# RWKV-7 mixer: triangular systems regrouped by head half instead of time half, both inversions moved ahead of the recurrence, PSUM banks re-dealt for the value projection

A Trainium2 kernel in Tile, reviewed for correctness before it was run.

## The reference

~~~python
import math
import jax, jax.numpy as jnp
from jax import lax
import numpy as np
D_MODEL = 1024
BATCH = 1
SEQ = 512
DEPTH = 2
N_MIXERS = 2
D_FF = ((8 * D_MODEL // 3 + 127) // 128) * 128
HALF_STEP = 0.5
RMS_EPS = 1e-6
MASK_VALUE = -1e30
NSA_HEAD_DIM = 64
NSA_HEADS = D_MODEL // NSA_HEAD_DIM
NSA_KV_HEADS = NSA_HEADS // 4
NSA_GROUP = NSA_HEADS // NSA_KV_HEADS
CMP_BLOCK = 32
CMP_STRIDE = 16
CMP_HIDDEN = NSA_HEAD_DIM
SEL_BLOCK = 64
N_SELECT = 16
WINDOW = 512
Q_BLOCK = 32
FORCED_SCORE = 1e4
NSA_IN = NSA_HEADS * NSA_HEAD_DIM + 6 * NSA_KV_HEADS * NSA_HEAD_DIM + 3 * NSA_HEADS
RWKV_HEAD_DIM = 64
RWKV_HEADS = D_MODEL // RWKV_HEAD_DIM
DECAY_LORA = max(32, int(round(1.8 * D_MODEL ** 0.5 / 32)) * 32)
AAA_LORA = max(32, int(round(1.8 * D_MODEL ** 0.5 / 32)) * 32)
GATE_LORA = max(32, int(round(0.6 * D_MODEL ** 0.8 / 32)) * 32)
GN_EPS = 64e-5
RWKV_IN = 3 * D_MODEL + DECAY_LORA + AAA_LORA + GATE_LORA
kernel_name = 'hybrid_nsa_rwkv7_macaron_sandwich'
def rms_norm(x, g):
    xf = x.astype(jnp.float32)
    y = xf * lax.rsqrt(jnp.mean(xf * xf, axis=-1, keepdims=True) + RMS_EPS)
    return (y * g.astype(jnp.float32)).astype(x.dtype)
def swiglu(x, w_gu, w_down):
    gate, up = jnp.split(x @ w_gu, 2, axis=-1)
    return (jax.nn.silu(gate) * up) @ w_down
def alibi_slopes(n_heads):
    return 2.0 ** (-8.0 * jnp.arange(1, n_heads + 1, dtype=jnp.float32) / n_heads)
def masked_softmax(scores, mask):
    p = jax.nn.softmax(jnp.where(mask, scores, MASK_VALUE), axis=-1)
    return jnp.where(mask, p, 0.0)
def nsa_mixer(u, w_in, pe_k, w_ck1, w_ck2, pe_v, w_cv1, w_cv2, w_out):
    B, S, _ = u.shape
    H, HK, G, HD = NSA_HEADS, NSA_KV_HEADS, NSA_GROUP, NSA_HEAD_DIM
    KV = HK * HD
    f32 = jnp.float32
    proj = u @ w_in
    cuts = [H * HD + i * KV for i in range(7)]
    q, kc, vc, ks, vs, kw, vw, gl = jnp.split(proj, cuts, axis=-1)
    q = (q * HD ** -0.5).reshape(B, S, HK, G, HD)
    kc, vc, ks, vs, kw, vw = [t.reshape(B, S, HK, HD) for t in (kc, vc, ks, vs, kw, vw)]
    gates = jax.nn.sigmoid(gl.astype(f32)).astype(u.dtype).reshape(B, S, HK, G, 3)
    n_cmp = (S - CMP_BLOCK) // CMP_STRIDE + 1
    cmp_idx = np.arange(n_cmp)[:, None] * CMP_STRIDE + np.arange(CMP_BLOCK)[None, :]
    def compress(t, pe, w1, w2):
        blocks = t[:, cmp_idx] + pe[None, None, :, None, :]
        hid = jax.nn.silu(jnp.einsum('bnlgd,ldc->bngc', blocks, w1))
        return jnp.einsum('bngc,cd->bngd', hid, w2)
    k_cmp = compress(kc, pe_k, w_ck1, w_ck2)
    v_cmp = compress(vc, pe_v, w_cv1, w_cv2)
    cmp_end = jnp.asarray(cmp_idx[:, -1], jnp.int32)
    n_sel = S // SEL_BLOCK
    k_top = min(N_SELECT, n_sel)
    cs = np.arange(n_cmp) * CMP_STRIDE
    bs = np.arange(n_sel) * SEL_BLOCK
    overlap = np.clip(np.minimum(cs[:, None] + CMP_BLOCK, bs[None, :] + SEL_BLOCK)
                      - np.maximum(cs[:, None], bs[None, :]), 0, None)
    cmp_to_sel = jnp.asarray(overlap / CMP_BLOCK, jnp.float32)
    k_blocks = ks.reshape(B, n_sel, SEL_BLOCK, HK, HD).transpose(0, 3, 1, 2, 4)
    v_blocks = vs.reshape(B, n_sel, SEL_BLOCK, HK, HD).transpose(0, 3, 1, 2, 4)
    gather_blocks = jax.vmap(jax.vmap(lambda blk, idx: blk[idx]))
    sel_ids = jnp.arange(n_sel)
    kw_pad = jnp.pad(kw, ((0, 0), (WINDOW, 0), (0, 0), (0, 0)))
    vw_pad = jnp.pad(vw, ((0, 0), (WINDOW, 0), (0, 0), (0, 0)))
    slopes = alibi_slopes(H).reshape(HK, G)[None, :, :, None, None]
    def query_block(qi):
        t0 = qi * Q_BLOCK
        tpos = t0 + jnp.arange(Q_BLOCK)
        qb = lax.dynamic_slice_in_dim(q, t0, Q_BLOCK, axis=1)
        gb = lax.dynamic_slice_in_dim(gates, t0, Q_BLOCK, axis=1)
        dist_c = tpos[:, None] - cmp_end[None, :]
        s_c = jnp.einsum('bqgrd,bngd->bgrqn', qb, k_cmp).astype(f32) - slopes * dist_c.astype(f32)
        p_c = masked_softmax(s_c, dist_c >= 0)
        o_c = jnp.einsum('bgrqn,bngd->bqgrd', p_c.astype(u.dtype), v_cmp)
        imp = jnp.einsum('bgrqn,ns->bgqs', p_c, cmp_to_sel)
        cur = (tpos // SEL_BLOCK)[:, None]
        forced = (sel_ids == 0) | (sel_ids == cur) | (sel_ids == cur - 1)
        visible = sel_ids * SEL_BLOCK <= tpos[:, None]
        imp = jnp.where(forced, FORCED_SCORE, jnp.where(visible, imp, -1.0))
        _, top = lax.top_k(imp, k_top)
        M = k_top * SEL_BLOCK
        k_g = gather_blocks(k_blocks, top).reshape(B, HK, Q_BLOCK, M, HD)
        v_g = gather_blocks(v_blocks, top).reshape(B, HK, Q_BLOCK, M, HD)
        spos = (top[..., None] * SEL_BLOCK + jnp.arange(SEL_BLOCK)).reshape(B, HK, Q_BLOCK, M)
        dist_s = (tpos[:, None] - spos)[:, :, None]
        s_s = jnp.einsum('bqgrd,bgqmd->bgrqm', qb, k_g).astype(f32) - slopes * dist_s.astype(f32)
        p_s = masked_softmax(s_s, dist_s >= 0)
        o_s = jnp.einsum('bgrqm,bgqmd->bqgrd', p_s.astype(u.dtype), v_g)
        kwb = lax.dynamic_slice_in_dim(kw_pad, t0, Q_BLOCK + WINDOW, axis=1)
        vwb = lax.dynamic_slice_in_dim(vw_pad, t0, Q_BLOCK + WINDOW, axis=1)
        wpos = t0 - WINDOW + jnp.arange(Q_BLOCK + WINDOW)
        dist_w = tpos[:, None] - wpos[None, :]
        mask_w = (dist_w >= 0) & (dist_w < WINDOW) & (wpos >= 0)[None, :]
        s_w = jnp.einsum('bqgrd,bkgd->bgrqk', qb, kwb).astype(f32) - slopes * dist_w.astype(f32)
        p_w = masked_softmax(s_w, mask_w)
        o_w = jnp.einsum('bgrqk,bkgd->bqgrd', p_w.astype(u.dtype), vwb)
        return gb[..., 0:1] * o_c + gb[..., 1:2] * o_s + gb[..., 2:3] * o_w
    out = lax.map(query_block, jnp.arange(S // Q_BLOCK))
    out = jnp.moveaxis(out, 0, 1).reshape(B, S, H * HD)
    return out @ w_out
def rwkv7_mixer(u, mu, w_in, w0, w_w2, a0, w_a2, w_g2, k_k, k_a, r_k, gn_w, gn_b, w_out):
    B, S, D = u.shape
    H, N = RWKV_HEADS, RWKV_HEAD_DIM
    f32 = jnp.float32
    xx = jnp.pad(u, ((0, 0), (1, 0), (0, 0)))[:, :-1] - u
    offs = np.cumsum((0, D, D, D, DECAY_LORA, AAA_LORA, GATE_LORA))
    def proj(i):
        return (u + xx * mu[i]) @ w_in[:, int(offs[i]):int(offs[i + 1])]
    r, k, v = proj(0), proj(1), proj(2)
    w = -jax.nn.softplus(-(w0 + jnp.tanh(proj(3)) @ w_w2).astype(f32)) - 0.5
    a = jax.nn.sigmoid((a0 + proj(4) @ w_a2).astype(f32))
    g = jax.nn.sigmoid(proj(5)) @ w_g2
    heads = lambda t: t.reshape(B, S, H, N)
    kk = heads((k * k_k).astype(f32))
    kk = kk / jnp.maximum(jnp.linalg.norm(kk, axis=-1, keepdims=True), 1e-12)
    k_mod = k.astype(f32) * (1.0 + (a - 1.0) * k_a.astype(f32))
    decay = jnp.exp(-jnp.exp(w))
    r_h, k_h, v_h = heads(r.astype(f32)), heads(k_mod), heads(v.astype(f32))
    a_h, w_h = heads(a), heads(decay)
    tm = lambda t: jnp.moveaxis(t, 1, 0)
    def step(state, inp):
        r_t, w_t, k_t, v_t, kk_t, a_t = inp
        sa = jnp.einsum('bhvk,bhk->bhv', state, -kk_t)
        state = (state * w_t[:, :, None, :] + sa[..., None] * (kk_t * a_t)[:, :, None, :]
                 + v_t[..., None] * k_t[:, :, None, :])
        return state, jnp.einsum('bhvk,bhk->bhv', state, r_t)
    state0 = jnp.zeros((B, H, N, N), f32)
    _, y = lax.scan(step, state0, (tm(r_h), tm(w_h), tm(k_h), tm(v_h), tm(kk), tm(a_h)))
    y = jnp.moveaxis(y, 0, 1)
    mean = jnp.mean(y, axis=-1, keepdims=True)
    var = jnp.mean(jnp.square(y - mean), axis=-1, keepdims=True)
    y = ((y - mean) * lax.rsqrt(var + GN_EPS)).reshape(B, S, D) * gn_w.astype(f32) + gn_b.astype(f32)
    bonus = jnp.sum(r_h * k_h * r_k.astype(f32), axis=-1, keepdims=True) * v_h
    y = (y + bonus.reshape(B, S, D)).astype(u.dtype) * g
    return y @ w_out
def setup_inputs(seed: int = 0) -> dict:
    key = jax.random.key(seed)
    keys = iter(jax.random.split(key, 48))
    f32 = jnp.float32
    L, D, HD = DEPTH, D_MODEL, NSA_HEAD_DIM
    n_a = len(range(0, DEPTH, N_MIXERS))
    n_b = len(range(1, DEPTH, N_MIXERS))
    def dense(shape, fan_in, scale=1.0):
        return scale * fan_in ** -0.5 * jax.random.normal(next(keys), shape, f32)
    def gain(shape):
        return 1.0 + 0.02 * jax.random.normal(next(keys), shape, f32)
    def small(shape, scale):
        return scale * jax.random.normal(next(keys), shape, f32)
    def unif(shape, lo, hi):
        return jax.random.uniform(next(keys), shape, f32, lo, hi)
    return {
        'x': jax.random.normal(next(keys), (BATCH, SEQ, D), f32),
        'ffn1_norm_pre': gain((L, D)),
        'ffn1_w_gu': dense((L, D, 2 * D_FF), D),
        'ffn1_w_down': dense((L, D_FF, D), D_FF),
        'ffn1_norm_post': gain((L, D)),
        'mix_norm_pre': gain((L, D)),
        'nsa_w_in': dense((n_a, D, NSA_IN), D),
        'nsa_pe_k': small((n_a, CMP_BLOCK, HD), 0.1),
        'nsa_w_ck1': dense((n_a, CMP_BLOCK, HD, CMP_HIDDEN), CMP_BLOCK * HD),
        'nsa_w_ck2': dense((n_a, CMP_HIDDEN, HD), CMP_HIDDEN),
        'nsa_pe_v': small((n_a, CMP_BLOCK, HD), 0.1),
        'nsa_w_cv1': dense((n_a, CMP_BLOCK, HD, CMP_HIDDEN), CMP_BLOCK * HD),
        'nsa_w_cv2': dense((n_a, CMP_HIDDEN, HD), CMP_HIDDEN),
        'nsa_w_out': dense((n_a, D, D), D),
        'rwkv_mu': unif((n_b, 6, D), 0.0, 1.0),
        'rwkv_w_in': dense((n_b, D, RWKV_IN), D),
        'rwkv_w0': unif((n_b, D), -6.0, 0.0),
        'rwkv_w_w2': dense((n_b, DECAY_LORA, D), DECAY_LORA, 0.1),
        'rwkv_a0': small((n_b, D), 0.1),
        'rwkv_w_a2': dense((n_b, AAA_LORA, D), AAA_LORA, 0.1),
        'rwkv_w_g2': dense((n_b, GATE_LORA, D), GATE_LORA),
        'rwkv_k_k': 0.85 + small((n_b, D), 0.02),
        'rwkv_k_a': gain((n_b, D)),
        'rwkv_r_k': small((n_b, RWKV_HEADS, RWKV_HEAD_DIM), 0.3),
        'rwkv_gn_w': gain((n_b, D)),
        'rwkv_gn_b': small((n_b, D), 0.02),
        'rwkv_w_out': dense((n_b, D, D), D),
        'mix_norm_post': gain((L, D)),
        'ffn2_norm_pre': gain((L, D)),
        'ffn2_w_gu': dense((L, D, 2 * D_FF), D),
        'ffn2_w_down': dense((L, D_FF, D), D_FF),
        'ffn2_norm_post': gain((L, D)),
    }
def reference(x, ffn1_norm_pre, ffn1_w_gu, ffn1_w_down, ffn1_norm_post, mix_norm_pre,
              nsa_w_in, nsa_pe_k, nsa_w_ck1, nsa_w_ck2, nsa_pe_v, nsa_w_cv1, nsa_w_cv2, nsa_w_out,
              rwkv_mu, rwkv_w_in, rwkv_w0, rwkv_w_w2, rwkv_a0, rwkv_w_a2, rwkv_w_g2, rwkv_k_k,
              rwkv_k_a, rwkv_r_k, rwkv_gn_w, rwkv_gn_b, rwkv_w_out, mix_norm_post,
              ffn2_norm_pre, ffn2_w_gu, ffn2_w_down, ffn2_norm_post):
    h = x
    for i in range(DEPTH):
        f = swiglu(rms_norm(h, ffn1_norm_pre[i]), ffn1_w_gu[i], ffn1_w_down[i])
        h = h + HALF_STEP * rms_norm(f, ffn1_norm_post[i])
        u = rms_norm(h, mix_norm_pre[i])
        j = i // N_MIXERS
        if i % N_MIXERS == 0:
            m = nsa_mixer(u, nsa_w_in[j], nsa_pe_k[j], nsa_w_ck1[j], nsa_w_ck2[j],
                          nsa_pe_v[j], nsa_w_cv1[j], nsa_w_cv2[j], nsa_w_out[j])
        else:
            m = rwkv7_mixer(u, rwkv_mu[j], rwkv_w_in[j], rwkv_w0[j], rwkv_w_w2[j], rwkv_a0[j],
                            rwkv_w_a2[j], rwkv_w_g2[j], rwkv_k_k[j], rwkv_k_a[j], rwkv_r_k[j],
                            rwkv_gn_w[j], rwkv_gn_b[j], rwkv_w_out[j])
        h = h + rms_norm(m, mix_norm_post[i])
        f = swiglu(rms_norm(h, ffn2_norm_pre[i]), ffn2_w_gu[i], ffn2_w_down[i])
        h = h + HALF_STEP * rms_norm(f, ffn2_norm_post[i])
    return h
_first_inputs = setup_inputs
def setup_inputs(seed=0):
    import zlib
    import numpy as np
    out = dict(_first_inputs(seed))
    spreads = {}
    factors = {'ffn1_norm_post': 3.385,
     'nsa_pe_k': 7.527,
     'rwkv_w_w2': 32.208,
     'rwkv_k_k': 34.264,
     'rwkv_k_a': 14.894,
     'rwkv_gn_w': 53.344,
     'rwkv_gn_b': 52.256,
     'ffn2_norm_pre': 3.874,
     'ffn2_norm_post': 5.796,
     'mix_norm_post': 3.437}
    for name, (base, spread) in spreads.items():
        noise = np.random.default_rng([zlib.crc32(name.encode()), seed]).standard_normal(out[name].shape)
        drawn = base * np.exp(spread * noise) if base else spread * noise
        out[name] = __import__('jax').numpy.asarray(drawn.astype(out[name].dtype))
    for name, factor in factors.items():
        out[name] = (out[name] * factor).astype(out[name].dtype)
    return out
_narrow_inputs = setup_inputs
def setup_inputs(seed=0):
    out = dict(_narrow_inputs(seed))
    wider = {'rwkv_k_k': 3.38, 'rwkv_gn_w': 5.5, 'rwkv_gn_b': 5.48, 'ffn2_norm_post': 3.3}
    for name, times in wider.items():
        mean = out[name].mean()
        out[name] = (mean + times * (out[name] - mean)).astype(out[name].dtype)
    return out
_drawn_inputs = setup_inputs
def setup_inputs(seed=0):
    import zlib
    import numpy as np
    out = dict(_drawn_inputs(seed))
    spreads = {}
    factors = {}
    for name, (base, spread) in spreads.items():
        noise = np.random.default_rng([zlib.crc32(name.encode()), seed]).standard_normal(out[name].shape)
        drawn = base * np.exp(spread * noise) if base else spread * noise
        out[name] = __import__('jax').numpy.asarray(drawn.astype(out[name].dtype))
    for name, factor in factors.items():
        out[name] = (out[name] * factor).astype(out[name].dtype)
    return out
~~~

## The kernel before

This version passed the check below.

Parts that the change does not touch are left out, as marked.

~~~python
import math
from itertools import chain
from contextlib import ExitStack
import numpy as np
import concourse.bass as bass
import concourse.tile as tile
from concourse import mybir
from concourse.masks import make_identity
F32 = mybir.dt.float32
F32R = mybir.dt.float32r
AF = mybir.ActivationFunctionType
OP = mybir.AluOpType
AX = mybir.AxisListType
PSUM = bass.MemoryType.PSUM
P = 128
S = 512
D = 1024
KT = D // P
FF = 2816
FT = FF // P
NB = S // P
CH = 1024
TAIL = 3
NRAW = 3
NW = 4
BIG = 1e30
HEADS = 16
HD = 64
NCMP = 31
C = 64
GN_EPS = 64e-5
KINDS = {"bank": (0, 1, 2, 3), "sc": (4, 5), "pt": (6, 7), "sa": (4, 5), "sb": (6, 7), "se": (2, 3)}
NSA_KINDS = {"bank": (0, 1), "sc": (4, 5), "pt": (6, 7, 3), "ac": (2,)}
NSA_LAST = {"bank": (0,), "sc": (4, 5), "pt": (6, 7, 3), "ac": (2, 1)}
ITEMS = [[([[(u, br) for u in us for br in range(2)] for us in ((0, 1), (2, 3))], (0, 1))]]
ITEMS += [[([[(u, br) for u in us] for us in ((0, 1), (2, 3))], (br,)) for br in range(2)]]
ITEMS += [[([[(u, br)] for u in range(4)], (br,)) for br in range(2)]] * 2
BASE, PACE = (2, 28, 47, 57), (1.4, 1.3, .5, .1)
EARLY = 2
NBIAS = 6
NSP = 9
NSQ = 5
NPT = 6
def weave(first, *others, every=1):
    for i, _ in enumerate(first):
        for g in others:
            if i % every == 0:
                next(g, None)
class Fill:
    def __init__(self, *gs):
        self.all = (i for g in gs for i in g)
        self.n = 0
# ... lines 53 to 56 left out
class Net:
    def __init__(self, ctx, tc, io):
        self.tc, self.nc, self.io = tc, tc.nc, io
        nc = self.nc
        self.const = ctx.enter_context(tc.tile_pool(name="const", bufs=1))
        self.act = ctx.enter_context(tc.tile_pool(name="act", bufs=1))
        self.ps = ctx.enter_context(tc.tile_pool(name="ps", bufs=4, space=PSUM))
        dram = ctx.enter_context(tc.tile_pool(name="park", bufs=1, space=bass.MemoryType.DRAM))
        self.hpark = dram.tile([S, D], F32, name="hpark")
        self.dram = dram
        self.ident = self.const.tile([P, P], F32, name="ident")
        self.mhalf = self.const.tile([P, 16], F32, name="mhalf")
        nc.vector.memset(self.mhalf, -0.5)
        self.wpool = ctx.enter_context(tc.tile_pool(name="wpool", bufs=1))
        self.prm = self.const.tile([P, 19 * KT], F32, name="prm")
# ... lines 72 to 88 left out
    def push(self, name, **kw):
        p = self.tc.tile_pool(name=name, bufs=1, **kw)
# ... lines 91 to 97 left out
    def open_h(self, src, gain=None):
        self.hpool = self.push("hpool")
        self.h = [self.hpool.tile([P, D], F32, name=f"h{b}") for b in range(NB)]
# ... lines 101 to 114 left out
    def bank(self, kind="bank"):
# ... lines 116 to 119 left out
        return self.ps.tile([P, 512], F32, tag=tag, name=tag, bufs=1)
    def slot(self, dtype=F32, shape=(P, S)):
        return self.slots.tile(list(shape), dtype, tag="slot", name="slot", bufs=self.nslots)
    def small(self, shape, name, bufs=4, dtype=F32):
        return self.work.tile(list(shape), dtype, tag=name, name=name, bufs=bufs)
    def raw_weights(self, raw=None):
        if raw is None:
            raw = self.wpool.tile([P, CH], F32, name="raw", bufs=NRAW)
# ... lines 128 to 130 left out
    def weights(self, eng=None, pins=(), raw=None):
# ... lines 132 to 134 left out
        hi = self.wpool.tile([P, CH], F32R, name="whi", bufs=NW)
        lo = self.wpool.tile([P, CH], F32R, name="wlo", bufs=NW)
# ... lines 137 to 144 left out
        return raw, hi, lo
    def ahead(self, c0):
        c, self.chunk = self.chunk, c0
        for _ in range(4):
# ... lines 149 to 154 left out
    def gain(self, name, i, tag):
        g = self.hpool.tile([P, D], F32, tag=tag, name=tag)
        self.nc.sync.dma_start(out=g, in_=self.io[name][i:i + 1, :].to_broadcast([P, D]))
        return g
    def mm3(self, out, lhs, rhs, start, stop, more=False):
# ... lines 160 to 162 left out
        return m
    def split(self, src, hi, lo, eng=None):
        i = self.nc.scalar.activation(hi, src, AF.Copy)
        return i, (eng or self.nc.vector).tensor_sub(lo, src, hi.bitcast(F32))
    def xn(self):
        return self.work.tile([P, D], F32, name="xn", bufs=4)
# ... lines 169 to 183 left out
    def prenorm(self, b, g, alone=False):
# ... lines 185 to 194 left out
        return x
    def by_feat(self, x, q, kind):
        t = self.bank(kind)
        for j in range(4):
            kt = q * 4 + j
            self.nc.tensor.transpose(t[:, j * P:(j + 1) * P], x[:, kt * P:(kt + 1) * P], self.ident)
        return t.rearrange("p (k c) -> p k c", k=4)
    def to_feat(self, b, x, xh, xl, kind=None):
        for q in range(2):
            tv = self.by_feat(x, q, kind or ("bank", "bank", "sc", "pt")[b])
# ... lines 205 to 216 left out
    def to_x(self, name, i, g=None):
        xh = self.act.tile([P, KT, S], F32R, name="xh")
        xl = self.act.tile([P, KT, S], F32R, name="xl")
# ... lines 220 to 222 left out
        return xh, xl, after
    def feat_tile(self, out, xh, xl, w=None, ts=slice(0, S)):
        raw, hi, lo = w or self.weights()
        part = lambda t, k: t[k // 4][:, P * (k % 4):P * (k % 4) + P] if isinstance(t, list) else t[:, P * k:P * k + P]
# ... lines 227 to 268 left out
    def combine(self, xh, xl):
        nc = self.nc
        H = S // 2
# ... lines 272 to 298 left out
    def strassen(self, xq):
        nc = self.nc
        H = S // 2
# ... lines 302 to 306 left out
        def pair(src, n):
            hi = self.wpool.tile([P, CH], F32R, name="whi", bufs=NW)
            lo = self.wpool.tile([P, CH], F32R, name="wlo", bufs=NW)
# ... lines 310 to 323 left out
        A, B, E = [self.bank(k) for k in ("sa", "sb", "se")]
# ... lines 325 to 342 left out
    def ffn(self, xh, xl, gpost, after, ahead=False):
        nc = self.nc
        H = S // 2
# ... lines 346 to 365 left out
    def open_pairs(self):
        pool = self.push("pairs", side="right")
        return [pool.tile([P, S], F32, name=f"pair{j}") for j in range(KT // 2)]
    def nsa(self, xh, xl):
# ... lines 370 to 374 left out
        G = HEADS // 4
        dist = loc.tile([P, S], F32, name="dist")
        distc = loc.tile([P, NB, 32], F32, name="distc")
        maskc = loc.tile([P, 4, 32], F32, name="maskc")
# ... lines 379 to 382 left out
        vt = [loc.tile([P, 2, G, 2, HD], F32R, name=f"vt{b}") for b in range(NB)]
        pick = loc.tile([64, 4, P], F32R, name="pick")
# ... lines 385 to 387 left out
        als = [loc.tile([P, NB, 32], F32, name=f"als{i}") for i in range(2)]
        for t in als:
            nc.gpsimd.memset(t, 0.0)
        gates = loc.tile([P, NB, 48], F32, name="gates")
        kcmp = loc.tile([P, G, 32], F32, name="kcmp")
        vbd = [loc.tile([P, P], F32, name=f"vbd{g}") for g in range(G)]
# ... lines 394 to 396 left out
        def qslot():
            return loc.tile([P, 2, S], F32R, tag="q", name="q", bufs=4)
        def kslot(name, bufs):
            return loc.tile([P, 2, S], F32R, tag=name, name=name, bufs=bufs)
        first = self.first_tiles(xh, xl)
        cw, kc2 = {}, {}
        for i, t in enumerate("kv"):
            cw[t] = [self.wpool.tile([P, CH], F32, tag="raw", name="raw", bufs=NRAW).rearrange("p (i c) -> p i c", i=16),
                     loc.tile([P, 16], F32, name=f"cpe{t}"), loc.tile([64, P], F32, name=f"cw2{t}")]
# ... lines 406 to 413 left out
        def compress(t):
            w1, pe, w2 = cw[t]
            pb_s = loc.tile([64, 1], F32, name=f"peb{t}")
            hid = loc.tile([64, G, 32], F32, name=f"chid{t}")
# ... lines 418 to 508 left out
        def compressed(g):
# ... lines 510 to 532 left out
            yield
        def turned(g):
            tp = self.bank()
            for b in range(NB):
# ... lines 537 to 540 left out
        def biases(g):
            for u in range(4):
                t = loc.tile([P, S], F32, name="bias", bufs=NBIAS)
# ... lines 544 to 593 left out
        def combine(g):
# ... lines 595 to 606 left out
            for j in range(2):
# ... lines 608 to 610 left out
                if len(opair) == KT // 2 and g >= G // 2:
                    t = self.act.tile([P, KT, S], F32, tag="xl", name="xl")
# ... lines 613 to 620 left out
                yield
        def steps(*gs):
            for g in gs:
                yield from g
# ... lines 625 to 639 left out
        for r, (g, b, _, brs) in enumerate(rounds):
# ... lines 641 to 652 left out
            for _ in outputs(g, b, brs):
                t += m / (len(brs) * (b + 1))
                while t >= 1:
                    t -= 1
                    next(ahead, None)
                fill.until(BASE[g] + int(n * PACE[g]))
                n += 1
            all_of(ahead)
        fill.until(1000)
        all_of(combine(G - 1))
        self.kinds = KINDS
        self.pop(2)
        return opair
    def to_u(self, name, i):
        u = self.act.tile([P, KT, S], F32, tag="xh", name="xh")
        g = self.gain(name, i, "gpre")
        def after(b):
            x = self.prenorm(b, g)
            for q in range(2):
                tv = self.by_feat(x, q, "bank" if b < 2 else ("sc", "pt")[b - 2])
                o = u[:, q * 4:q * 4 + 4, b * P:(b + 1) * P]
                if q or b < 2:
                    self.nc.scalar.activation(o, tv, AF.Copy)
                else:
                    self.nc.vector.tensor_copy(o, tv)
        return u, after
    def rwkv(self, u, layer):
        nc, io = self.nc, self.io
        KAPPA = math.exp(-0.5)
        NC, HC, HS = S // C, S // C // 2, S // 2
        base = self.chunk
        self.kinds = {"bank": (0, 1, 2, 3, 4, 5), "low": (3, 4, 5, 6), "ot": (6, 7), "bon": (7,), "iv": (6, 7),
                      "acc": (0, 1, 2, 3), "g": (0, 1), "tr": (2, 3), "y": (4, 5), "d": (6, 7), "fin": (4, 5, 6, 7)}
        self.kinds.update({f"f{b}": (b, 4 + b) for b in range(NB)})
        self.turn = {}
        self.open_work()
        vp = self.push("rwkv")
        big = lambda: vp.tile([P, D], F32, tag="big", name="big", bufs=8)
        two = lambda: vp.tile([P, D], F32, tag="two", name="two", bufs=4)
        ab = lambda: vp.tile([P, 4 * D], F32, tag="ab", name="ab", bufs=4)
        tmp = lambda: vp.tile([P, S], F32, name="tmp", bufs=4)
        halves = lambda t: [t.bitcast(F32R)[:, S * i:S * i + S] for i in range(2)]
        self.xn = big
        self.junk = lambda: vp.tile([P, 512], F32, tag="tb", name="junk", bufs=2)
        prm, (mu, omu, par) = self.prm, self.prm_parts()
        W0, A0, KK, KA, RK, GB, OKA = range(7)
        own = [slice(0, 64), slice(64, 128)]
        lo, hi = own
        tri = vp.tile([P, 2 * C], F32, name="tri")
        nc.sync.dma_start(out=tri, in_=self.cst("tri"))
        ind = vp.tile([P, 64], F32, name="ind")
        nc.sync.dma_start(out=ind, in_=self.cst("ind"))
        sel = two().bitcast(F32R)[0:64]
        st = big()
        nc.sync.dma_start(out=st[0:64], in_=self.cst("sel"))
        nc.gpsimd.tensor_copy(sel, st[0:64])
        keep = big()[:, 0:S]
        nc.vector.memset(keep, 1.0)
        nc.vector.memset(keep[:, 0:S:C], 0.0)
        vpark = self.dram.tile([S, D], F32, name="vpark")
        gpark = self.dram.tile([P + 32, S], F32, name="gpark")
        NL = 16
        wide = self.act.tile([P, KT * S], F32, tag="xl", name="xl")
        cums = [wide[:, S * j:S * j + S] for j in range(KT)]
        pc = vp.tile([P, KT, NC], F32, name="pc")
        bonx = vp.tile([P, NC, KT, 2], F32, name="bonx")
# ... lines 719 to 723 left out
        def mix(i, kt, eng):
            t = big()
            h, l = halves(t)
            x = vp.tile([P, S], F32, tag="tb", name="tb", bufs=2)
# ... lines 728 to 732 left out
        AB = [[ab().rearrange("p (j c t) -> p j c t", j=4, c=NC) for _ in range(2)] for _ in range(2)]
        sides = lambda j: [t[:, j % 4] for t in AB[j // 4]]
        def decay():
# ... lines 736 to 738 left out
            wm = [view(self.wpool.tile([P, CH], F32R, name="whi", bufs=NW).bitcast(F32)) for _ in range(2)]
# ... lines 740 to 762 left out
            for j in range(KT):
# ... lines 764 to 768 left out
                B = sides(j)[1]
# ... lines 770 to 774 left out
        def gate():
# ... lines 776 to 784 left out
            for n, r0, pb in zip((P, 32), (0, P), pbs):
                t = tmp()
                nc.scalar.activation(t[0:n], pb[0:n], AF.Sigmoid)
                nc.sync.dma_start(out=gpark[r0:r0 + n], in_=t[0:n])
                gs.append(t[0:n, S - 1:S])
        def decays():
            kap = self.small([P, 2], "kap", 1)
            last = sides(KT - 1)[1][:, NC - 1, 2 * C - 1:]
            for i, k in enumerate((KAPPA, -KAPPA)):
                nc.vector.tensor_scalar(kap[:, i:i + 1], last, 0.0, k, op0=OP.mult, op1=OP.add)
                for g in gs:
                    n = g.shape[0]
                    nc.vector.scalar_tensor_tensor(kap[0:n, i:i + 1], g, 0.0, kap[0:n, i:i + 1], op0=OP.mult, op1=OP.add)
            for j in range(KT):
                A, B = sides(j)
                nc.scalar.activation(A[:, :, C:], v3(cums[j]), AF.Exp, scale=kap[:, 1:2])
                nc.scalar.activation(cums[j], cums[j], AF.Exp, scale=kap[:, 0:1])
                nc.scalar.activation(A[:, :, 0:C], B[:, :, C:], AF.Identity, scale=par(KA, j), bias=par(OKA, j))
                nc.gpsimd.tensor_copy(pc[:, j, :], A[:, :, 2 * C - 1])
                yield
        anchor, raws = {}, {}
        def load(n):
            if n not in raws:
                self.chunk = base + n
                raws[n] = self.raw_weights()
            return raws.pop(n)
        def dense(i, off, evict, eng, other=iter(()), done=None, xs=None, then=None):
            xs = xs or {}
            for g in range(2):
                acc = [self.bank() for _ in range(4)]
                for kp in range(KT // 2):
                    w = self.weights(raw=load(off + 4 * g + kp))
                    anchor["act"], anchor["sp"] = self.last_hi, self.last_raw
                    for kk in range(2):
                        kt = 2 * kp + kk
                        if g == 0 and kt not in xs:
                            xs[kt] = mix(i, kt, eng())
                        for n in range(4):
                            ns, ws = slice(P * n, P * n + P), slice(512 * kk + P * n, 512 * kk + P * n + P)
                            if i == 2:
                                lhs, rhs = [t[:, ns] for t in xs[kt]], [t[:, 512 * kk:512 * kk + 512] for t in w[1:]]
                            else:
                                lhs, rhs = [t[:, ws] for t in w[1:]], xs[kt]
                            anchor["pe"] = self.mm3(acc[n], lhs, rhs, kt == 0, kt == KT - 1)
                        next(other, None)
                        if g and then:
                            then(kt)
                        yield
                for n in range(4):
                    evict(g, n, acc[n])
                    yield
                if done:
                    yield from done(g)
        n2 = {}
        def key(g, n, acc):
            j = 4 * g + n
            A, B = sides(j)
            if n == 0:
                n2[g] = self.bank("bon")
            k, kk = v3(acc), par(KK, j)
            sq, en = tmp(), v3(tmp())
            nc.scalar.activation(sq, acc, AF.Square, scale=kk)
            nc.vector.tensor_mul(en, k, v3(cums[j]))
            nc.tensor.matmul(n2[g][0:32, :], ind[:, 30 - 2 * j:62 - 2 * j], sq, start=n == 0, stop=n == 3)
            nc.vector.scalar_tensor_tensor(B[:, :, 0:C], en, kk, B[:, :, C:], op0=OP.mult, op1=OP.mult)
            (nc.vector if j == KT - 1 else nc.gpsimd).tensor_mul(B[:, :, C:], en, A[:, :, 0:C])
            nc.scalar.activation(A[:, :, 0:1], k[:, :, 0:1], AF.Copy, scale=kk)
            nc.vector.scalar_tensor_tensor(A[:, :, 1:C], k[:, :, 1:], kk, A[:, :, C:2 * C - 1], op0=OP.mult, op1=OP.mult)
        def root(g, ts=slice(0, S)):
            t = tmp()[0:32, ts]
            r = rinv[g][:, ts]
            nc.scalar.activation(t, n2[g][0:32, ts], AF.Sqrt)
            nc.vector.tensor_scalar(t, t, 1e-12, None, op0=OP.max)
            nc.vector.reciprocal(t, t)
            self.split(t, r[0:32], r[32:64])
        def normalise(g, c0, n):
            cs, ts = slice(c0, c0 + n), slice(c0 * C, (c0 + n) * C)
            for j in range(4 * g, 4 * g + 4):
                pb = self.bank("ot")[:, 0:n * C]
                nc.tensor.matmul(pb, sel[:, j * P:j * P + P], rinv[g][:, ts], start=True, stop=True)
                A, B = sides(j)
                for t in (B, A):
                    nc.vector.tensor_mul(t[:, cs, 0:C], t[:, cs, 0:C], v3(pb))
                yield
        md = [self.dram.tile([32, 2, C, C], F32, name=f"md{th}") for th in range(2)]
        rinv = [vp.tile([64, S], F32R, name="rinv", bufs=1) for _ in range(2)]
        def systems(g, th):
            mask = tri[:, 0:C].rearrange("p (o t) -> p o t", o=1).to_broadcast([P, 2 * HC, C])
            for jp in range(2 * g, 2 * g + 2):
                gb = self.bank("ot").rearrange("p (q t) -> p q t", t=C)
                for q in range(2 * HC):
                    A, B = sides(2 * jp + q // HC)
                    c = HC * th + q % HC
                    for e in range(2):
                        nc.tensor.matmul(gb[own[e], q, :], B[own[e], c, 0:C], A[own[e], c, 0:C], start=True, stop=True)
                gs = two()[:, 0:S].rearrange("p (q t) -> p q t", t=C)
                nc.vector.tensor_tensor(gs, gb, mask, op=OP.mult)
                nc.sync.dma_start(out=md[th][8 * jp:8 * jp + 8].rearrange("q e s t -> (e s) q t"), in_=gs)
                yield
        inv = [[wide[:, D * (2 * th + h):D * (2 * th + h) + D].rearrange("p (q t) -> p q t", t=C) for h in range(2)]
               for th in range(2)]
        iv = lambda: two().rearrange("p (q t) -> p q t", q=32)
        hq = [slice(0, 16), slice(16, 32)]
        Ts = {}
        def corners(th):
            for h, mt in enumerate(inv[th]):
                for e in range(2):
                    nc.sync.dma_start(out=mt[64 * e:64 * e + 32, :, 32:64],
                                      in_=md[th][hq[h], e, 0:32, 32:64].rearrange("q s t -> s q t"))
                    nc.gpsimd.memset(mt[64 * e + 32:64 * e + 64, :, 0:32], 0.0)
        def blocks(th):
            ms = iv()
            for k in range(2):
                ks = slice(32 * k, 32 * k + 32)
                nc.sync.dma_start(out=ms[64 * k:64 * k + 64], in_=md[th][:, :, ks, ks].rearrange("q e s t -> (q e) s t"))
            T = Ts[th] = iv()
            nc.gpsimd.memset(T, 0.0)
            nc.gpsimd.memset(T.rearrange("p i k -> p (i k)")[:, 0:1024:33], 1.0)
            for j in range(31):
                n, m = 31 - j, j + 1
                with self.tc.high_priority():
                    t = vp.tile([P, 256], F32, name="tmpi")[:, 0:n * m].rearrange("p (i k) -> p i k", i=n)
                    nc.gpsimd.tensor_tensor(t, ms[:, j, j + 1:32].rearrange("p (i o) -> p i o", o=1).to_broadcast([P, n, m]),
                                            T[:, j:j + 1, 0:m].to_broadcast([P, n, m]), op=OP.mult)
                    nc.gpsimd.tensor_tensor(T[:, j + 1:32, 0:m], T[:, j + 1:32, 0:m], t, op=OP.subtract)
                yield
        def whole(th):
            with ExitStack() as ctx:
                for i in anchor.values():
                    ctx.enter_context(self.tc.issue_after(i.ins))
                weave(double(th, *convert(th)))
        def convert(th):
            td = self.dram.tile([2, P, 1024], F32, name=f"td{th}")
            T = Ts[th]
# ... lines 919 to 930 left out
            return t11, iv()
        def double(th, t11, z):
            for w in range(2):
                for h, mt in enumerate(inv[th]):
# ... lines 935 to 950 left out
        def receive(g, n, acc):
            A = sides(4 * g + n)[0]
            nc.vector.tensor_mul(A[:, :, C:], A[:, :, C:], v3(acc))
        def bonus():
            bon = self.bank("bon")
            for j in range(KT):
                A, B = sides(j)
# ... lines 958 to 967 left out
            yield
        def value(g, b, acc):
            t = tmp()
            if b % 2:
# ... lines 972 to 975 left out
        NU, NX = 2 * NC, 6
        heads = [(j, e) for j in range(4) for e in range(2)]
        St, yn, bv, Gm, Tt, Y, Dn, rm, vr, vs = [{} for _ in range(10)]
        mask = vp.tile([P, P], F32, name="mask")
        nc.vector.tensor_copy(mask, tri)
        nc.vector.memset(mask[lo, 0:C], 0.0)
        quad = lambda t: t.rearrange("p (j d) -> p j d", j=4)
        bc = lambda t: t.rearrange("p (j o) -> p j o", o=1).to_broadcast([P, 4, C])
        def places():
            t = self.act.tile([P, KT * S], F32, tag="xh", name="xh")
            X = [t[:, 512 * i:512 * i + 512].rearrange("p (j e d) -> p j e d", j=4, e=2) for i in range(NX)]
            nc.gpsimd.memset(t[lo, 0:512 * NX], 0.0)
            t = t[:, 512 * NX:]
            for h in range(2):
                St[h], rm[h] = quad(t[:, 512 * h:512 * h + 256]), quad(t[:, 512 * h + 256:512 * h + 512])
            more = [tmp() for _ in range(4)]
            s1 = [quad(more[2][:, 256 * h:256 * h + 256]) for h in range(2)]
            nc.sync.dma_start(out=more[3][0:64], in_=io["rwkv_gnw"][0:1, :].to_broadcast([64, 512]))
            nc.sync.dma_start(out=more[3][64:128], in_=io["rwkv_gnw"][1:2, :].to_broadcast([64, 512]))
            for h in range(2):
                Y[h], Dn[h] = self.bank("y"), self.bank("d")
            return X, s1, [quad(more[i // 2][:, 256 * (i % 2):256 * (i % 2) + 256]) for i in range(4)], more[3]
        def products(u):
            c, hf = divmod(u, 2)
            A, B = AB[hf]
            gb = [self.bank("g") for _ in range(2)]
            for j in range(4):
                for e in range(2):
                    nc.tensor.matmul(gb[e][:, j * P:j * P + P], B[own[e], j, c, :], A[own[e], j, c, :],
                                     start=True, stop=True)
            return gb
        def masked(u, gb):
            gm = Gm[u] = big().rearrange("p (e j t) -> p e j t", e=2, j=4)
            for e in range(2):
                nc.vector.tensor_tensor(gm[:, e], gb[e].rearrange("p (j t) -> p j t", j=4),
                                        mask.rearrange("p (o t) -> p o t", o=1).to_broadcast([P, 4, P]), op=OP.mult)
        def turned(u):
            c, hf = divmod(u, 2)
            if hf == 0:
                Tt[c] = big()
            tp = self.bank("tr")
            for j in range(4):
                nc.tensor.transpose(tp[:, j * P:j * P + P], AB[hf][1][:, j, c, :], self.ident)
            nc.scalar.activation(Tt[c][:, 512 * hf:512 * hf + 512], tp, AF.Copy)
        def given(u, x):
            c, hf = divmod(u, 2)
            out = quad(Dn[hf][:, 0:256])
            for j, e in heads:
                nc.tensor.matmul(out[own[e], j, :], Gm[u][:, e, j, 0:C], x[:, j, e, :], start=j == 0, stop=c == 0 and j == 3,
                                 skip_group_check=True)
        def cycle(u, X, s1, bvs, gw):
            c, hf = divmod(u, 2)
            now, old = 0 <= u < NU, 0 <= u - 1 < NU
            lc, lh = divmod(u - 1, 2)
            if old:
                x = X[(u - 1) % NX]
                sa = quad(Dn[lh][:, 256:512])
                for j, e in heads:
                    nc.tensor.matmul(sa[own[e], j, :], inv[lc // HC][lh][own[e], HC * j + lc % HC, :], rm[lh][own[e], j, :],
                                     start=True, stop=True)
                for e in range(2):
                    nc.scalar.activation(x[lo, :, e, :], sa[own[e]], AF.Copy)
            if now:
                A = AB[hf][0]
                if c:
                    for i, out in ((0, quad(Dn[hf][:, 0:256])), (C, quad(Y[hf][:, 0:256]))):
                        for j, e in heads:
                            nc.tensor.matmul(out[own[e], j, :], A[own[e], j, c, i:i + C], St[hf][own[e], j, :],
                                             start=i > 0 and j == 0, stop=i == 0 and j == 3, skip_group_check=True)
                nc.scalar.activation(rm[hf], quad(Dn[hf][:, 0:256]), AF.Copy, scale=-1.0)
            if old:
                if lc < NC - 1:
                    ds = quad(Dn[lh][:, 256:512])
                    for j, e in heads:
                        nc.tensor.matmul(ds[own[e], j, :], Tt[lc][:, 512 * lh + P * j + C * e:512 * lh + P * j + C * e + C],
                                         x[:, j, e, :], start=True, stop=True)
                y = quad(Y[lh][:, 0:256])
                for j, e in heads:
                    nc.tensor.matmul(y[own[e], j, :], Gm[u - 1][:, e, j, C:], x[:, j, e, :], start=lc == 0 and j == 0, stop=j == 3,
                                     skip_group_check=True)
                if lc < NC - 1:
                    t = ds
                    if lc:
                        t = s1[lh]
                        nc.vector.tensor_add(t, St[lh], ds)
                    pcb = pc[:, 4 * lh:4 * lh + 4, lc:lc + 1].to_broadcast([P, 4, C])
                    nc.vector.tensor_mul(St[lh], t, pcb)
                sm = self.small([P, 4], "gs")
                nc.vector.tensor_reduce(sm, y, axis=AX.X, op=OP.add)
                nc.vector.tensor_scalar(sm, sm, -1.0 / C, None, op0=OP.mult)
            if u + 1 < NU:
                given(u + 1, X[(u + 1) % NX])
# ... lines 1068 to 1081 left out
            if u + 1 < NU:
                d, h = divmod(u + 1, 2)
                bv[u + 1] = bvs[(u + 1) % 4]
                for e in range(2):
                    bx = bonx[hi, d, 4 * h:4 * h + 4, e:e + 1].to_broadcast([64, 4, C])
                    nc.gpsimd.tensor_tensor(bv[u + 1][own[e]], X[(u + 1) % NX][hi, :, e, :], bx, op=OP.mult)
            if u + 2 < NU:
                turned(u + 2)
                masked(u + 2, products(u + 2))
            if old:
                th, cl = divmod(lc, HC)
                if cl == 0:
                    yt[th, lh] = (two if th else big)().rearrange("p (c j d) -> p c j d", c=HC, j=4)
                yn[u - 1] = yt[th, lh][:, cl]
                for j in range(4):
                    nc.scalar.activation(yn[u - 1][:, j, :], y[:, j, :], AF.Identity, bias=sm[:, j:j + 1])
        yt = {}
        def fetch(u, X):
            c, hf = divmod(u, 2)
            nc.sync.dma_start(out=X[u % NX][hi].rearrange("p j e d -> p (j e d)"),
                              in_=vpark[c * C:c * C + C, hf * 512:hf * 512 + 512])
        def run(X, s1, bvs, gw):
            E = mybir.EngineType
            with self.tc.manual_schedule(engines={E.PE, E.DVE, E.Activation, E.Pool}):
                for u in range(-1, NU + 3):
                    cycle(u, X, s1, bvs, gw)
                    if u == 5:
                        dbl = double(1, *convert(1))
                    if u >= 7:
                        next(dbl, None)
                    if u >= 1 and u + NX - 1 < NU:
                        fetch(u + NX - 1, X)
        pairs = {}
        def finish():
            self.chunk = base + 29
            raw, wh, wl = self.weights()
            gh, gl = halves(big())
            t = tmp()
            nc.sync.dma_start(out=t, in_=gpark[0:P])
            self.split(t, gh, gl)
            raw = self.raw_weights()
            wr, gr, t = self.wpool.tile([P, CH], F32R, name="whi", bufs=NW), halves(big())[0], tmp()
            for i in range(3):
                nc.sync.dma_start(out=t[32 * i:32 * i + 32], in_=gpark[P:P + 32])
            for x, y, q in ((wr, raw, 2), (gr, t, 1)):
                qs = slice(32 * q, 32 * q + 32)
                nc.scalar.activation(x[0:96], y[0:96], AF.Copy)
                nc.vector.tensor_sub(x[qs], y[qs], x[qs].bitcast(F32))
            terms = ((wh, gh), (wh, gl), (wl, gh), (wr[0:96], gr[0:96]))
            for jp in range(4):
                if jp % 2 == 0:
                    prs = ab().bitcast(F32R).rearrange("p (i w t) -> p i w t", i=4, w=2)
                ys = [tmp() for _ in range(2)]
                for th in range(2):
                    tp = self.bank("fin")
                    for c in range(HC):
                        yv = yt[th, jp // 2][:, c, 2 * (jp % 2):2 * (jp % 2) + 2, :]
                        nc.tensor.transpose(tp[:, c * P:c * P + P], yv.rearrange("p j d -> p (j d)"), self.ident)
                    tv = tp.rearrange("p (c e t) -> p c e t", c=HC, e=2)
                    for e in range(2):
                        nc.scalar.activation(v3(ys[e][:, HS * th:HS * th + HS]), tv[:, :, e, :], AF.Identity,
                                             bias=par(GB, 2 * jp + e))
                for e in range(2):
                    i = 2 * jp + e
                    gp = self.bank("fin")
                    for n, (w, x) in enumerate(terms):
                        nc.tensor.matmul(gp, w[:, i * P:i * P + P], x, start=n == 0, stop=n == 3)
# ... lines 1149 to 1151 left out
                yield
        def steps(*gs):
            for g in gs:
                yield from g
        low = decay()
        next(low)
        gx.extend(mix(5, kt, nc.vector) for kt in range(KT))
        weave(low, gate())
        vec = lambda: nc.vector
        def heads_of(g):
            if g == 0:
                root(0)
                yield from normalise(0, 0, NC)
                yield from steps(systems(0, 0), systems(0, 1))
        mixed = {}
        def early(kt):
            mixed[kt] = mix(0, kt, nc.gpsimd)
        weave(steps(dense(1, 5, key, vec, decays(), heads_of, then=early)))
        reads = dense(0, 13, receive, vec, xs=mixed)
        for th in range(2):
            root(1, slice(HS * th, HS * th + HS))
            weave(normalise(1, HC * th, HC))
            weave(systems(1, th))
            corners(th)
            weave(blocks(th))
        weave(reads)
        weave(bonus())
        fill = dense(2, 21, value, vec)
        for _ in range(9):
            next(fill)
        whole(0)
        weave(fill)
        X, *places = places()
        for u in range(NX):
            fetch(u, X)
        for u in range(2):
            turned(u)
            masked(u, products(u))
        self.kinds["iv"] = (2, 3)
        run(X, *places)
        gains = []
        for nm in ("mix_norm_post", "ffn2_norm_pre"):
            g = big()
            nc.sync.dma_start(out=g, in_=io[nm][layer:layer + 1, :].to_broadcast([P, D]))
            gains.append(g)
        hh = ab().rearrange("p (b d) -> p b d", b=NB)
        self.h = [hh[:, b] for b in range(NB)]
        for b in range(NB):
            nc.sync.dma_start(out=self.h[b], in_=self.hpark[b * P:b * P + P, :])
        fin = finish()
        off = base + 31
        acc = [self.bank("acc") for _ in range(4)]
        for kp in range(KT // 2):
            next(fin, None)
            self.chunk = off + kp
            w = self.weights()
            for kk in range(2):
                kt = 2 * kp + kk
                for b in range(NB):
                    self.mm3(acc[b], [t[:, b * P:b * P + P] for t in pairs[kt]],
                             [t[:, 512 * kk:512 * kk + 512] for t in w[1:]], kt == 0, kt == KT - 1)
        weave(fin)
        self.chunk = off + 4
        ws = [self.weights() for _ in range(4)]
        xh, xl = [self.act.tile([P, KT, S], F32R, tag=t, name=t) for t in ("xh", "xl")]
        self.turn["fin"] = 0
        for b in range(NB):
            other = self.bank("fin")
            for kt in range(KT):
                self.mm3(other, [t[:, b * P:b * P + P] for t in pairs[kt]],
                         [t[:, 512 * (kt % 2):512 * (kt % 2) + 512] for t in ws[kt // 2][1:]], kt == 0, kt == KT - 1)
            self.postnorm(b, (acc[b], other), gains[0], 1.0)
            self.park(b, self.hpark)
            self.to_feat(b, self.prenorm(b, gains[1]), xh, xl, f"f{b}")
# ... lines 1226 to 1234 left out
def pack_halves(w):
    return w.reshape(KT // 2, 2, P, 2, 512).transpose(3, 0, 2, 1, 4).reshape(KT, P, CH)
def pack_cols(w, c0, n):
    return w[:, c0:c0 + n * P].reshape(KT, P, n, P).transpose(2, 1, 0, 3).reshape(n, P, CH)
def pack_nsa(w_in):
    q = pack_cols(w_in, 0, 8)
    kc, vc, ks, _, kw, _ = [pack_cols(w_in, 1024 + 256 * i, 2) for i in range(6)]
    def v(c0):
        return w_in[:, c0:c0 + 256].reshape(2, 4, P, 256).transpose(0, 2, 1, 3).reshape(2, P, CH)
    gl = np.concatenate([w_in[:, 2560:], np.zeros((D, P - 48), w_in.dtype)], axis=1)
# ... lines 1245 to 1251 left out
def _consts():
# ... lines 1253 to 1260 left out
    n = np.tile(np.arange(32), 4)[None, :]
# ... lines 1262 to 1280 left out
_CONSTS = _consts()
CONST = {}
# ... lines 1283 to 1286 left out
CONSTS = np.concatenate(list(_CONSTS.values()), axis=1)
PERM = np.arange(D).reshape(4, 2, 2, 64).transpose(0, 2, 1, 3).reshape(-1)
# ... lines 1289 to 1299 left out
def build(tc, out, io):
    with ExitStack() as ctx:
# ... lines 1302 to 1307 left out
        for layer in range(2):
# ... lines 1309 to 1320 left out
            if layer == 0:
# ... lines 1322 to 1328 left out
                def src(j):
                    hi, lo = [parts.tile([P, S], F32R, name="part", bufs=12) for _ in range(2)]
# ... lines 1331 to 1379 left out
def kernel(**inputs):
# ... lines 1381 to 1384 left out
    io = {k: nc.dram_tensor(f"in_{k}", v.shape, mybir.dt.from_np(v.dtype), kind="ExternalInput").ap()
          for k, v in arrays.items()}
    out = nc.dram_tensor("out_h", (S, D), F32, kind="ExternalOutput").ap()
# ... lines 1388 to 1392 left out
~~~

## The change

The 64×64 triangular systems are now grouped by head half `g` (four feature tiles, all eight chunks) instead of by time half. Each half can then be normalised, built and block-inverted as soon as its key projection is evicted, inside `dense(1, ...)`. Both block completions, `whole(0)` and `whole(1)`, run between steps of the value projection, so the recurrence no longer carries the second inversion. The value projection gets bank sets `v0` and `v1`, leaving room for the inversions and for the first two units' products. `finish` takes its gate staging from one `two` tile instead of two `tmp` tiles.

~~~diff
--- before.py
+++ after.py
@@ -681,9 +681,10 @@
         KAPPA = math.exp(-0.5)
         NC, HC, HS = S // C, S // C // 2, S // 2
         base = self.chunk
         self.kinds = {"bank": (0, 1, 2, 3, 4, 5), "low": (3, 4, 5, 6), "ot": (6, 7), "bon": (7,), "iv": (6, 7),
-                      "acc": (0, 1, 2, 3), "g": (0, 1), "tr": (2, 3), "y": (4, 5), "d": (6, 7), "fin": (4, 5, 6, 7)}
+                      "acc": (0, 1, 2, 3), "g": (0, 1), "tr": (2, 3), "y": (4, 5), "d": (6, 7), "fin": (4, 5, 6, 7),
+                      "v0": (0, 1, 6, 7), "v1": (2, 3, 4, 5)}
         self.kinds.update({f"f{b}": (b, 4 + b) for b in range(NB)})
         self.turn = {}
         self.open_work()
         vp = self.push("rwkv")
@@ -810,9 +811,9 @@
             return raws.pop(n)
         def dense(i, off, evict, eng, other=iter(()), done=None, xs=None, then=None):
             xs = xs or {}
             for g in range(2):
-                acc = [self.bank() for _ in range(4)]
+                acc = [self.bank(f"v{g}" if i == 2 else "bank") for _ in range(4)]
                 for kp in range(KT // 2):
                     w = self.weights(raw=load(off + 4 * g + kp))
                     anchor["act"], anchor["sp"] = self.last_hi, self.last_raw
                     for kk in range(2):
@@ -849,38 +850,36 @@
             nc.vector.scalar_tensor_tensor(B[:, :, 0:C], en, kk, B[:, :, C:], op0=OP.mult, op1=OP.mult)
             (nc.vector if j == KT - 1 else nc.gpsimd).tensor_mul(B[:, :, C:], en, A[:, :, 0:C])
             nc.scalar.activation(A[:, :, 0:1], k[:, :, 0:1], AF.Copy, scale=kk)
             nc.vector.scalar_tensor_tensor(A[:, :, 1:C], k[:, :, 1:], kk, A[:, :, C:2 * C - 1], op0=OP.mult, op1=OP.mult)
-        def root(g, ts=slice(0, S)):
-            t = tmp()[0:32, ts]
-            r = rinv[g][:, ts]
-            nc.scalar.activation(t, n2[g][0:32, ts], AF.Sqrt)
+        def root(g):
+            t = tmp()[0:32]
+            r = rinv[g]
+            nc.scalar.activation(t, n2[g][0:32], AF.Sqrt)
             nc.vector.tensor_scalar(t, t, 1e-12, None, op0=OP.max)
             nc.vector.reciprocal(t, t)
             self.split(t, r[0:32], r[32:64])
-        def normalise(g, c0, n):
-            cs, ts = slice(c0, c0 + n), slice(c0 * C, (c0 + n) * C)
+        def normalise(g):
             for j in range(4 * g, 4 * g + 4):
-                pb = self.bank("ot")[:, 0:n * C]
-                nc.tensor.matmul(pb, sel[:, j * P:j * P + P], rinv[g][:, ts], start=True, stop=True)
+                pb = self.bank("ot")
+                nc.tensor.matmul(pb, sel[:, j * P:j * P + P], rinv[g], start=True, stop=True)
                 A, B = sides(j)
                 for t in (B, A):
-                    nc.vector.tensor_mul(t[:, cs, 0:C], t[:, cs, 0:C], v3(pb))
+                    nc.vector.tensor_mul(t[:, :, 0:C], t[:, :, 0:C], v3(pb))
                 yield
-        md = [self.dram.tile([32, 2, C, C], F32, name=f"md{th}") for th in range(2)]
+        md = [self.dram.tile([32, 2, C, C], F32, name=f"md{g}") for g in range(2)]
         rinv = [vp.tile([64, S], F32R, name="rinv", bufs=1) for _ in range(2)]
-        def systems(g, th):
-            mask = tri[:, 0:C].rearrange("p (o t) -> p o t", o=1).to_broadcast([P, 2 * HC, C])
-            for jp in range(2 * g, 2 * g + 2):
+        def systems(g):
+            mask = tri[:, 0:C].rearrange("p (o t) -> p o t", o=1).to_broadcast([P, NC, C])
+            for j in range(4 * g, 4 * g + 4):
                 gb = self.bank("ot").rearrange("p (q t) -> p q t", t=C)
-                for q in range(2 * HC):
-                    A, B = sides(2 * jp + q // HC)
-                    c = HC * th + q % HC
+                A, B = sides(j)
+                for c in range(NC):
                     for e in range(2):
-                        nc.tensor.matmul(gb[own[e], q, :], B[own[e], c, 0:C], A[own[e], c, 0:C], start=True, stop=True)
+                        nc.tensor.matmul(gb[own[e], c, :], B[own[e], c, 0:C], A[own[e], c, 0:C], start=True, stop=True)
                 gs = two()[:, 0:S].rearrange("p (q t) -> p q t", t=C)
                 nc.vector.tensor_tensor(gs, gb, mask, op=OP.mult)
-                nc.sync.dma_start(out=md[th][8 * jp:8 * jp + 8].rearrange("q e s t -> (e s) q t"), in_=gs)
+                nc.sync.dma_start(out=md[g][NC * (j % 4):NC * (j % 4) + NC].rearrange("q e s t -> (e s) q t"), in_=gs)
                 yield
         inv = [[wide[:, D * (2 * th + h):D * (2 * th + h) + D].rearrange("p (q t) -> p q t", t=C) for h in range(2)]
                for th in range(2)]
         iv = lambda: two().rearrange("p (q t) -> p q t", q=32)
@@ -1008,13 +1007,13 @@
             gm = Gm[u] = big().rearrange("p (e j t) -> p e j t", e=2, j=4)
             for e in range(2):
                 nc.vector.tensor_tensor(gm[:, e], gb[e].rearrange("p (j t) -> p j t", j=4),
                                         mask.rearrange("p (o t) -> p o t", o=1).to_broadcast([P, 4, P]), op=OP.mult)
-        def turned(u):
+        def turned(u, kind="tr"):
             c, hf = divmod(u, 2)
             if hf == 0:
                 Tt[c] = big()
-            tp = self.bank("tr")
+            tp = self.bank(kind)
             for j in range(4):
                 nc.tensor.transpose(tp[:, j * P:j * P + P], AB[hf][1][:, j, c, :], self.ident)
             nc.scalar.activation(Tt[c][:, 512 * hf:512 * hf + 512], tp, AF.Copy)
         def given(u, x):
@@ -1030,9 +1029,9 @@
             if old:
                 x = X[(u - 1) % NX]
                 sa = quad(Dn[lh][:, 256:512])
                 for j, e in heads:
-                    nc.tensor.matmul(sa[own[e], j, :], inv[lc // HC][lh][own[e], HC * j + lc % HC, :], rm[lh][own[e], j, :],
+                    nc.tensor.matmul(sa[own[e], j, :], inv[lh][j // 2][own[e], NC * (j % 2) + lc, :], rm[lh][own[e], j, :],
                                      start=True, stop=True)
                 for e in range(2):
                     nc.scalar.activation(x[lo, :, e, :], sa[own[e]], AF.Copy)
             if now:
@@ -1104,24 +1103,21 @@
             E = mybir.EngineType
             with self.tc.manual_schedule(engines={E.PE, E.DVE, E.Activation, E.Pool}):
                 for u in range(-1, NU + 3):
                     cycle(u, X, s1, bvs, gw)
-                    if u == 5:
-                        dbl = double(1, *convert(1))
-                    if u >= 7:
-                        next(dbl, None)
                     if u >= 1 and u + NX - 1 < NU:
                         fetch(u + NX - 1, X)
         pairs = {}
         def finish():
             self.chunk = base + 29
             raw, wh, wl = self.weights()
             gh, gl = halves(big())
-            t = tmp()
+            both = two()
+            t, t2 = both[:, 0:S], both[:, S:2 * S]
             nc.sync.dma_start(out=t, in_=gpark[0:P])
             self.split(t, gh, gl)
             raw = self.raw_weights()
-            wr, gr, t = self.wpool.tile([P, CH], F32R, name="whi", bufs=NW), halves(big())[0], tmp()
+            wr, gr, t = self.wpool.tile([P, CH], F32R, name="whi", bufs=NW), halves(big())[0], t2
             for i in range(3):
                 nc.sync.dma_start(out=t[32 * i:32 * i + 32], in_=gpark[P:P + 32])
             for x, y, q in ((wr, raw, 2), (gr, t, 1)):
                 qs = slice(32 * q, 32 * q + 32)
@@ -1158,37 +1154,35 @@
         gx.extend(mix(5, kt, nc.vector) for kt in range(KT))
         weave(low, gate())
         vec = lambda: nc.vector
         def heads_of(g):
-            if g == 0:
-                root(0)
-                yield from normalise(0, 0, NC)
-                yield from steps(systems(0, 0), systems(0, 1))
+            root(g)
+            yield from steps(normalise(g), systems(g))
+            corners(g)
+            yield from blocks(g)
         mixed = {}
         def early(kt):
             mixed[kt] = mix(0, kt, nc.gpsimd)
         weave(steps(dense(1, 5, key, vec, decays(), heads_of, then=early)))
         reads = dense(0, 13, receive, vec, xs=mixed)
-        for th in range(2):
-            root(1, slice(HS * th, HS * th + HS))
-            weave(normalise(1, HC * th, HC))
-            weave(systems(1, th))
-            corners(th)
-            weave(blocks(th))
         weave(reads)
         weave(bonus())
         fill = dense(2, 21, value, vec)
         for _ in range(9):
             next(fill)
         whole(0)
+        for _ in range(7):
+            next(fill)
+        for u in range(2):
+            turned(u, "g")
+            masked(u, products(u))
+            for _ in range(2):
+                next(fill)
+        whole(1)
         weave(fill)
         X, *places = places()
         for u in range(NX):
             fetch(u, X)
-        for u in range(2):
-            turned(u)
-            masked(u, products(u))
-        self.kinds["iv"] = (2, 3)
         run(X, *places)
         gains = []
         for nm in ("mix_norm_post", "ffn2_norm_pre"):
             g = big()
~~~

## The check

The check is the build for the chip, then a run in the instruction-level simulator with its race detector on. The run must end, and the outputs must be finite and agree with the reference within bounds. The ways it can end:

A. it passes
B. a data race: two accesses to the same memory (SBUF, PSUM or DRAM) that nothing orders, a PSUM bank conflict among them
C. a semaphore race: a wait that different increments can meet, or an increment or clear that is not ordered with a wait and can change what the wait sees
D. deadlock or hang: instructions wait on each other for ever, whether the build finds the cycle, the simulator stops, or the run times out
E. NaN or inf turns up in an output or on the way
F. wrong values: finite, but they differ from the reference by more than the check allows
G. a read of memory that was never written or still holds another tile's data, or an access out of bounds
H. the build refuses the kernel: no space, an operand or instruction that the hardware rules do not allow, or a check of the builder such as low-precision accumulation
I. the chip stops the program with an error

## The review, before the run

**System layout.** `systems(g)` stores tile j, chunk c at row `NC * (j % 4) + c` of `md[g]`, rows 0 to 31. `hq` splits these at 16, so row 8·j+c sits in `inv[g][j // 2]` at `8 * (j % 2) + c`. The reader uses `inv[lh][j // 2][own[e], NC * (j % 2) + lc, :]`, with local j in half `lh`, so the two agree for all 64 (j, c) pairs. `blocks` and `corners` treat the 32 rows as unrelated. `convert` and `double` are partly hidden, but their visible parts address only `Ts[th]`, `inv[th]` and `td`.

**`inv` over `cums`.** Both are views of `wide`. `inv[0]` covers columns 0–2047, which is `cums[0..3]`, and `inv[1]` covers `cums[4..7]`. `corners(0)` now runs before the second key group.
- `decays` gets eight `next(other, None)` calls in group 0, so all eight tiles are exponentiated by then.
- `key` for group 0 has read `cums[0..3]`, and group 1 reads only `cums[4..7]`.
- The old code also overwrote part of every `cums` tile before `receive` and `bonus`, so neither needs it.

Safe.

**`two`, four slots.**
- During `blocks(0)`: `sel`, `ms`, `T0`.
- During `systems(1)`: those three plus one transient `gs`.
- During `blocks(1)`: `T0`, `ms`, `T1`.
- `convert(0)` runs with `T0` and `T1` alive, exactly as before.
- `convert(1)` can wait for `double(0)` to release its pair, and `double(0)` does not wait for `convert(1)`.
- `finish` holds two `yt` tiles plus `both`, three in all. The two halves of `both` are 512 columns each of 1024.

**`big`, eight slots.** The value projection holds eight `xs`. Nine plus seven `next(fill)` calls make 16: eight products and four evictions of group 0, then kt 0–3 of group 1. Four slots are then free by trace order. `Tt[0]`, `Gm[0]` and `Gm[1]` need three.

**`tmp`.** `places` holds all four through the recurrence. The old `convert(1)` ran inside that stretch, so it takes none, and the evictions cannot starve behind it.

**PSUM, the place of least trust.** `v0` puts the group-0 accumulators in banks 0, 1, 6, 7. `whole(0)` is traced after only `evict(0, 0)`, and its `iv` tiles use 6 and 7. The evictions of those two accumulators come later in the text.
- This is a wait, not a cycle. The evictions need only finished matmuls, a `tmp` slot and a DMA.
- `issue_after` only adds edges from earlier anchors to the instructions of `whole`.
- The earlier, passing version had the same shape: `normalise(1, 0, HC)` took bank 7 as `ot` while the second `root(1, ...)` had yet to read `n2[1]` there.

**Other banks.**
- `turned(u, "g")` and `products(u)` take `g` banks 0, then 1 and 0, then 1, then 0 and 1. The two banks of each product stay distinct and six takes keep the parity. The accumulators in 0 and 1 are evicted at steps 9 and 10.
- `v1` uses 2–5, clear of `g` and `iv`.
- `Y` and `Dn` are taken after all evictions and after `whole(1)`.
- `n2[1]` takes bank 7 after `systems(0)` and is read by `root(1)` before the next `ot`. Its four-step accumulation meets no foreign write.

**Early products.** `turned` and `masked` for units 0 and 1 need the finished A and B. `weave(reads)` and `weave(bonus())` precede them, and the old code shows that `value` does not alter them.

**Single `rinv` slot.** `rinv[1]` is first written in `root(1)`, after the last read of `rinv[0]` in `normalise(0)`.

**Recurrence.** `inv[1]` is now needed from unit 1, consumed at u = 2. `whole(1)` is traced before `run`, and the reads depend on its writes to `wide`. The `fetch` calls still follow all `vpark` writes.

**Shapes and numerics.** The mask is `[P, 8, 64]`, as before. `normalise` at full width is the old `normalise(0, 0, NC)`. The arithmetic per element is unchanged, no new storage is allocated, and no call keeps an old signature.

Chances: A 0.80, B 0.02, C 0.01, D 0.06, E 0.01, F 0.05, G 0.02, H 0.02, I 0.01.
Forecast: A

## The result

The version passed the check. It also gave the right result on a Trainium2 chip.

## Which parts matter

Each of these was run through the same check:

- the change without its part at lines 685 to 814 (from `"acc": (0, 1, 2, 3), "g": (0, 1), "tr": (2, 3), "y": (4, 5), "d": (6, `) of the kernel before: passed the check

## Why

The version passed. The explanation rests on the printed code, one further run, and the version before as a reference that also passed.

**Index of the inverses.** `systems(g)` stores feature tile j, chunk c at row `NC * (j % 4) + c` of `md[g]`. With `hq` cutting 32 rows at 16, half `g` has local tiles 0 and 1 in `inv[g][0]` and tiles 2 and 3 in `inv[g][1]`. The reader, `inv[lh][j // 2][own[e], NC * (j % 2) + lc, :]`, names the same place. Keeping the old reader would have stayed in bounds. For `lh = 0`, j = 2, `lc = 0` it gives `inv[0][0]` row 8, which now holds tile 1, chunk 0. That would give wrong values (not run).

**`inv` over `cums`.** Both are views of `wide`, and `inv[0]` covers the columns of `cums[0..3]`.
- `corners(0)` now comes before the second key group. Its writes are safe because `key` for group 0 read `cums[0..3]` in the evictions before `done(0)`.
- `decays()` is stepped eight times in group 0, so all eight tiles are exponentiated by then.
- Group 1 reads only `cums[4..7]`, and `corners(1)` follows those reads.
- Had `corners(0)` written into `inv[1]`, group 1's `key` would have read corner data in place of decays (not run).

**When the second inverse is needed.** Half 1 is first read at `cycle(2)`, for unit 1. `whole(1)` is traced before `run`. The old in-loop steps, `if u >= 7:`, would have come after that read (not run). Removing them also makes `self.kinds["iv"] = (2, 3)` needless: `whole(1)` ends in the text before `places` takes `Y` and `Dn`.

**Order inside the value projection.** Nine calls of `next(fill)` are eight products and `evict(0, 0)`. Seven more are three evictions and four products of group 1. The four calls in the loop over the early units make 20, the last product of group 1. `whole(1)` is therefore traced after the group-0 evictions and all projection matmuls.

**PSUM.** With `v0` dealt in order, two group-0 accumulators lie in banks 6 and 7.
- In code order the waiter comes first: the `iv` writes of `whole(0)`. The later evictions of those accumulators hold the banks.
- The evictions need the finished group-0 matmuls, a `tmp` slot and a DMA, and, as far as the printed lines show, nothing from `whole(0)`. There is no cycle as long as they may be scheduled ahead, and the build accepted it.

The run without lines 685 to 814 returns the accumulators to `"bank"`, which has no bank 6 or 7, and it passed as well. In the simulator the new deal is therefore neither needed for a correct result nor harmful to it.

Each matmul of `systems` uses `start=True, stop=True` on its own 64 columns of its own partition half. The Trainium skill's PSUM page says that such a start clears status bits over the bank, in the quadrants it writes, but not data. Since nothing accumulates there, the neighbours survive.

**Slots.** In `finish`, `both` and the two `yt` tiles of the second time half make three of four `two` slots. The second staging tile is written in partitions 0 to 95 and read as `[0:96]`.

**Not settled.** The bodies of `bank`, `convert`, `double` and `value` are largely left out. That `value` leaves A and B alone, as the early products require, is supported by the pass but not by a printed line. No run isolates the regrouping, the early products or the `finish` staging.

## On a chip

This version also gave the right result on a Trainium2 chip, so for it the simulator's verdict was borne out. For the run with the `v0`/`v1` part left out, only the simulator check is shown. The PSUM page of the Trainium skill says that colliding accesses to one bank and quadrant raise an error and can return wrong data, so that variant's different bank overlap has no chip evidence here.

## The review in hindsight

The forecast was right. The deciding steps were the match of all 64 (j, c) pairs between `md[g]` and the new `inv` index, and the view of `inv[0]` as exactly `cums[0..3]`, whose last readers come before `corners(0)`.

The place named as least trusted, the `v0` accumulators in banks 6 and 7 under `whole(0)`, was judged "a wait, not a cycle". The pass agrees. The run without that part shows further that the simulator's verdict does not depend on the new deal.

One count was loose: for `systems(1)` the review keeps `sel` and the first `ms` among the held `two` tiles. The last printed reader of `ms` lies in `blocks(0)` and that of `sel` in `normalise(1)`, both earlier in the text, so of the three `T0` alone has later printed readers. The error is on the cautious side and changes nothing.

The review's claim that `value` does not alter A and B was inferred from the old code, where the first products came after `value`. That order alone does not show it; the new version's pass supports it.

## What to carry to other kernels

When a batch of systems is regrouped, write out storage row against reader index for every loop variable: an old index can stay in bounds and name another system. When work moves earlier over a shared buffer, list the last reader of each column range it overwrites, and the first trip that now needs its result. When PSUM banks are re-dealt, find each bank taken by a tile written before the old tile's last read in the text, and check that this read needs nothing from the waiting work and may be issued ahead of it.
